# A change to a kernel

A Trainium2 kernel in Tile. Each change is traced through the code before it is run; then its result is given, and at the end why.

## The inputs

From the reference program:

~~~python
D_MODEL = 1024
BATCH = 1
SEQ = 256
DEPTH = 1
D_MIX = D_MODEL
ATT_WIDTH = D_MIX // 2
POOL_WIDTH = D_MIX - ATT_WIDTH
HEAD_DIM = 64
N_HEADS = ATT_WIDTH // HEAD_DIM
IDX_HEADS = 4
IDX_DIM = 64
IDX_ROPE_DIM = 32
INDEX_TOPK = 256
POOL_WINDOWS = (2, 4, 8, 16)
N_POOL_GROUPS = len(POOL_WINDOWS)
POOL_CH = POOL_WIDTH // N_POOL_GROUPS
D_FF = 2816
ROPE_THETA = 10000.0
NORM_EPS = 1e-6
Q_BLOCK = 128
IN_SPLITS = (ATT_WIDTH, ATT_WIDTH, ATT_WIDTH, IDX_HEADS * IDX_DIM, IDX_DIM, IDX_HEADS, POOL_WIDTH)
IN_COLS = sum(IN_SPLITS)
CHUNK = 128
A_WIDTH = D_MODEL
A_HEADS = 8
A_HEAD_DIM = A_WIDTH // A_HEADS
B_WIDTH = D_MODEL
B_GROUPS = 16
B_GROUP_DIM = B_WIDTH // B_GROUPS
CONV_WIDTH = 3
D_FF_2 = ((8 * D_MODEL // 3 + 127) // 128) * 128
N_IN = 2 * A_WIDTH + 3 * B_WIDTH + 2 * D_MODEL
EPS = 1e-6
_drawn_inputs = setup_inputs
def setup_inputs(seed=0):
    out = dict(first_inputs(seed))
    for name, value in second_inputs(seed + 1).items():
        if name != "x":
            out[name + "_2"] = value
    return out
def setup_inputs(seed=0):
    import zlib
    import numpy as np
    out = dict(_drawn_inputs(seed))
    spreads = {}
    factors = {'ffn1_norm': 2.995,
     'q_norm': 8.0,
     'k_norm': 8.0,
     'ffn2_norm': 6.077,
     'sgu_norm_2': 36.528,
     'sgu_b_2': 33.128,
     'ffn2_norm_2': 29.32,
     'pool_scale': 3.932,
     'ffn1_norm_2': 8.0,
     'mix_norm_2': 4.77}
    for name, (base, spread) in spreads.items():
        noise = np.random.default_rng([zlib.crc32(name.encode()), seed]).standard_normal(out[name].shape)
        drawn = base * np.exp(spread * noise) if base else spread * noise
        out[name] = __import__('jax').numpy.asarray(drawn.astype(out[name].dtype))
    for name, factor in factors.items():
        out[name] = (out[name] * factor).astype(out[name].dtype)
    return out
~~~

## The kernel

This version passes the check below.

~~~python
from contextlib import ExitStack
import numpy as np
import concourse.bacc as bacc
import concourse.bass as bass
import concourse.tile as tile
from concourse import mybir
from concourse.bass_utils import run_bass_kernel_spmd
F32 = mybir.dt.float32
F32R = mybir.dt.float32r
AF = mybir.ActivationFunctionType
ALU = mybir.AluOpType
AX = mybir.AxisListType
PSUM = bass.MemoryType.PSUM
P = 128
T = 256
D = 1024
KD = D // P
FF = 2816
KF = FF // P
HD = 64
NH = 8
EPS = 1e-6
NORMS = ("ffn1_norm", "mix_norm", "ffn2_norm", "ffn1_norm_2", "mix_norm_2", "ffn2_norm_2", "final_norm_2")
WINDOWS = (2, 4, 8, 16)
TOPK = 64
NEG = -3.0e38
TAKEN = -3.3e38
TAKEN_EDGE = -3.2e38
MASKED = -1.0e30
class Block:
    def __init__(self, ctx, tc, a, out):
        self.tc, self.nc, self.a, self.out = tc, tc.nc, a, out
        pool = lambda name, bufs, **k: ctx.enter_context(tc.tile_pool(name=name, bufs=bufs, **k))
        self.const = pool("const", 1)
        self.raw = pool("raw", 3)
        self.wsp = pool("wsp", 6)
        self.big = pool("big", 1)
        self.work = pool("work", 2)
        self.small = pool("small", 4)
        self.psum = pool("psum", 8, space=PSUM)
    def ps(self, shape=(P, 512)):
        return self.psum.tile(list(shape), F32, tag="ps", name="ps")
    def part(self, raw):
        n = raw.shape[1]
        hi = self.wsp.tile([P, 1024], F32R, tag="whi", name="whi")[:, :n]
        lo = self.wsp.tile([P, 1024], F32R, tag="wlo", name="wlo")[:, :n]
        self.split(hi, lo, raw)
        return hi, lo
    def weights(self, src, cuts=(0, 1024, 2048)):
        raw = self.raw.tile([P, 2048], F32, tag="raw", name="raw")
        self.nc.sync.dma_start(raw[:, : src.shape[1]], src)
        return [(c, e, self.part(raw[:, c:e])) for c, e in zip(cuts, cuts[1:])]
    def at(self, w, col, n=P):
        c, _, x = next(p for p in w if p[0] <= col and col + n <= p[1])
        return tuple(y[:, col - c : col - c + n] for y in x)
    def split(self, hi, lo, x):
        self.nc.scalar.activation(hi, x, AF.Copy)
        self.nc.vector.tensor_tensor(lo, x, hi.bitcast(F32), op=ALU.subtract)
    def mm3(self, ps, a, b, start, stop):
        mm = self.nc.tensor.matmul
        mm(ps, lhsT=a[0], rhs=b[0], start=start, stop=False)
        mm(ps, lhsT=a[0], rhs=b[1], start=False, stop=False)
        mm(ps, lhsT=a[1], rhs=b[0], start=False, stop=stop)
    def mm(self, ps, a, b, start=True, stop=True):
        self.nc.tensor.matmul(ps, lhsT=a, rhs=b, start=start, stop=stop)
    def rsqrt(self, out, in_, scale):
        n = in_.shape[1]
        v = self.small.tile([P, 32], F32, tag="var", name="var")[:, :n]
        self.nc.vector.tensor_scalar(v, in_, scale, EPS, op0=ALU.mult, op1=ALU.add)
        self.nc.gpsimd.tensor_tensor(out, v, self.mhalf[:, :n], op=ALU.pow)
    def pair(self, x, s):
        return x[0][s], x[1][s]
    def feed(self, j, norm, squares=True):
        nc = self.nc
        x = self.X[:, j, :]
        if norm != "final_norm_2":
            g = self.gains[:, NORMS.index(norm) * KD + j :][:, :1]
            if j == 0:
                self.hT = [self.big.tile([P, KD, T], F32R, tag=f"hT{i}", name=f"hT{i}") for i in range(2)]
            hi, lo = self.hT[0][:, j, :], self.hT[1][:, j, :]
            nc.scalar.activation(hi, x, AF.Copy, scale=g)
            nc.vector.scalar_tensor_tensor(lo, x, g, hi.bitcast(F32), op0=ALU.mult, op1=ALU.subtract)
        if squares:
            self.squares(j)
    def squares(self, j):
        nc, x = self.nc, self.X[:, j, :]
        if j == 0:
            self.S = self.work.tile([P, T], F32, tag="S", name="S")
            nc.scalar.activation(self.S, x, AF.Square)
        else:
            sq = self.work.tile([P, T], F32, tag="sq", name="sq")
            nc.scalar.activation(sq, x, AF.Square)
            nc.vector.tensor_tensor(self.S, self.S, sq, op=ALU.add)
    def rstd(self):
        ps = self.ps()
        for t in range(2):
            self.mm(ps[:, t : t + 1], self.S[:, t * P : t * P + P], self.ones[:, :1])
        r = self.small.tile([P, 2], F32, tag="rstd", name="rstd")
        self.rsqrt(r, ps[:, :2], 1.0 / D)
        return r
    def spread(self, r):
        pr = self.ps()
        for t in range(2):
            dg = self.work.tile([P, P], F32, tag="dg", name="dg")
            self.nc.vector.tensor_scalar(dg, self.ident, r[:, t : t + 1], None, op0=ALU.mult)
            self.mm(pr[:, t * P : t * P + P], self.ones, dg)
        return pr[:, :T]
    def row(self, r):
        R = self.work.tile([P, T], F32, tag="R", name="R")
        self.nc.scalar.activation(R, self.spread(r), AF.Copy)
        return R
    def products(self, items, steps=(range(KD - 1), (KD - 1,))):
        for ks in steps:
            for ps, w, col in items:
                for k in ks:
                    self.mm3(ps[:, :T], self.at(w, col + k * P), self.pair(self.hT, (slice(None), k)), k == 0, k == KD - 1)
    def token_major(self, accs, src, n, c):
        w = self.weights(src[c], (0, 2 * n, 4 * n))
        for t in range(2):
            for kk in range(4):
                k = c * 4 + kk
                self.mm3(accs[t][:, :n], self.pair(self.hT, (slice(None), k, slice(t * P, t * P + P))),
                         self.at(w, kk * n, n), k == 0, k == KD - 1)
    def add(self, j, ps, scale):
        x = self.X[:, j, :]
        self.nc.vector.scalar_tensor_tensor(x, ps[:, :T], scale, x, op0=ALU.mult, op1=ALU.add)
    def cold_start(self, x, w_gu, norm, ps):
        nc = self.nc
        raw = self.raw.tile([P, 2, KD, P], F32, tag="raw", name="raw")
        src = w_gu.rearrange("p (m k c) -> p m k c", m=2, c=P)
        w = [self.wsp.tile([P, 2, KD // 2, P], F32R, tag=f"w{n}", name="w") for _ in range(2) for n in ("hi", "lo")]
        for k in range(0, KD, 2):
            s = slice(k, k + 2)
            nc.sync.dma_start(self.X[:, s, :], x[:, s, :])
            nc.sync.dma_start(raw[:, :, s, :], src[:, :, s, :])
            for i in s.start, s.start + 1:
                self.feed(i, norm, False)
            hi, lo = w[k // 4 * 2 : k // 4 * 2 + 2]
            s = slice(k % 4, k % 4 + 2)
            for m in range(2):
                self.split(hi[:, m, s, :], lo[:, m, s, :], raw[:, m, k : k + 2, :])
            for m in range(2):
                for i in range(k, k + 2):
                    self.mm3(ps[m][:, :T], (hi[:, m, i % 4, :], lo[:, m, i % 4, :]), self.pair(self.hT, (slice(None), i)),
                             i == 0, i == KD - 1)
        nc.sync.dma_start(self.ident, self.a["ident"])
        for j in range(KD):
            self.squares(j)
    def ffn(self, w_gu, w_d, following, x=None, meanwhile=None):
        nc = self.nc
        with self.tc.tile_pool(name="act", bufs=1) as pool:
            act = [pool.tile([P, KF, T], F32R, tag=f"act{i}", name=f"act{i}") for i in range(2)]
            held = []
            for j in range(KF):
                G, U = self.ps(), self.ps()
                if x is not None and j == 0:
                    self.cold_start(x, w_gu[0], "ffn1_norm", (G, U))
                else:
                    w = self.weights(w_gu[j])
                    self.products([(G, w, 0), (U, w, D)])
                if j == 4 and meanwhile:
                    meanwhile()
                held.append((j, G, U))
                if j == 0:
                    r = self.rstd()
                    continue
                if j == 1:
                    R = self.row(r)
                for i, G, U in held:
                    gn = self.work.tile([P, T], F32, tag="gn", name="gn")
                    nc.vector.tensor_tensor(gn, G[:, :T], R, op=ALU.mult)
                    un = self.work.tile([P, T], F32, tag="un", name="un")
                    nc.vector.tensor_tensor(un, U[:, :T], R, op=ALU.mult)
                    sg = self.work.tile([P, T], F32, tag="sg", name="sg")
                    nc.scalar.activation(sg, gn, AF.Silu)
                    pr = self.work.tile([P, T], F32, tag="pr", name="pr")
                    nc.vector.tensor_tensor(pr, un, sg, op=ALU.mult)
                    self.split(act[0][:, i, :], act[1][:, i, :], pr)
                held = []
            n = KF // 2
            for j in range(KD):
                ps = self.ps()
                for c in range(2):
                    w = self.weights(w_d[2 * j + c], (0, 6 * P, n * P))
                    for i in range(n):
                        k = c * n + i
                        self.mm3(ps[:, :T], self.at(w, i * P),
                                 self.pair(act, (slice(None), k)), k == 0, k == KF - 1)
                self.add(j, ps, 0.5)
                self.feed(j, following)
    def rope(self, dst, src, C, S, heads, half):
        nc = self.nc
        t1 = self.m1.tile([P, heads, 2 * half], F32, tag="rope1", name="rope1", bufs=2)
        nc.vector.tensor_tensor(t1, src, C[:, None, :].to_broadcast([P, heads, 2 * half]), op=ALU.mult)
        t2 = self.m1.tile([P, heads, 2 * half], F32, tag="rope2", name="rope2", bufs=2)
        for i in range(2):
            o, s = slice(i * half, i * half + half), slice(half - i * half, 2 * half - i * half)
            nc.vector.tensor_tensor(t2[:, :, o], src[:, :, s], S[:, None, o].to_broadcast([P, heads, half]), op=ALU.mult)
        nc.vector.tensor_tensor(dst, t1, t2, op=ALU.add)
    def mixer1_tables(self):
        nc, a, c1 = self.nc, self.a, self.c1
        load = lambda name, shape: self.load(c1, name, shape)
        cosq, sinq = load("cosq", [P, 2, 64]), load("sinq", [P, 2, 64])
        self.cosi, self.sini = load("cosi", [P, 2, 32]), load("sini", [P, 2, 32])
        self.causal, self.ncausal = load("causal", [P, 2, T]), load("ncausal", [P, 2, T])
        self.band, self.pw, self.pscale = load("band", [P, 4, 384]), load("pool_w", [P, 4, P]), load("pool_scale", [P, 4])
        self.tabs = {}
        for n in ("q", "k"):
            g = c1.tile([P, HD], F32, tag=f"{n}g", name=f"{n}g")
            nc.sync.dma_start(g, a[f"{n}_norm"].to_broadcast([P, HD]))
            C = c1.tile([P, 2, HD], F32, tag=f"{n}C", name=f"{n}C")
            S = c1.tile([P, 2, HD], F32, tag=f"{n}S", name=f"{n}S")
            nc.vector.tensor_tensor(C, cosq, g[:, None, :].to_broadcast([P, 2, HD]), op=ALU.mult)
            for i in range(2):
                o, s = slice(i * 32, i * 32 + 32), slice(32 - i * 32, 64 - i * 32)
                nc.vector.tensor_tensor(S[:, :, o], sinq[:, :, o], g[:, None, s].to_broadcast([P, 2, 32]), op=ALU.mult)
            self.tabs[n] = (C, S)
    def mixer1(self, following):
        nc, a = self.nc, self.a
        NI = 324
        order = [0, 2, 4, 6, 1, 3, 5, 7]
        accs = {}
        def products(name, c, n=512):
            if c == 0:
                accs[name] = [self.ps() for _ in range(2)]
            self.token_major(accs[name], a[f"w_{name}"], n, c)
        products("idx", 0, NI)
        products("idx", 1, NI)
        rt = self.rstd()
        products("q", 0)
        rr = self.small.tile([P, 2], F32, tag="rr", name="rr")
        nc.vector.tensor_tensor(rr, rt, rt, op=ALU.mult)
        nc.vector.tensor_scalar(rr, rr, 1.0 / HD, None, op0=ALU.mult)
        qiT, wi = [], []
        kiT = self.m1.tile([P, T], F32, tag="kiT", name="kiT")
        for t in range(2):
            r, pi = rt[:, t : t + 1], accs["idx"][t]
            R = self.m1.tile([P, 6, HD], F32, tag="R", name="R", bufs=2)
            nc.scalar.activation(R[:, 0:5, :], pi[:, 0:320].rearrange("p (h d) -> p h d", d=HD), AF.Copy, scale=r)
            w = self.m1.tile([P, 4], F32, tag="wi", name="wi", bufs=2)
            nc.vector.tensor_scalar(w, pi[:, 320:324], r, 0.5 * HD ** -0.5, op0=ALU.mult, op1=ALU.mult)
            wi.append(w)
            self.rope(R[:, 0:5, 0:32], R[:, 0:5, 0:32], self.cosi[:, t, :], self.sini[:, t, :], 5, 16)
            nc.vector.tensor_copy(R[:, 5, :], R[:, 4, :])
            pt = self.ps((P, 3, P))
            for i in range(3):
                nc.tensor.transpose(pt[:, i, :], R[:, 2 * i : 2 * i + 2, :].rearrange("p h d -> p (h d)"), self.ident)
            qT = self.m1.tile([P, 2, P], F32, tag="qiT", name="qiT", bufs=2)
            nc.scalar.activation(qT, pt[:, 0:2, :], AF.Copy)
            nc.scalar.activation(kiT[:, t * P : t * P + P], pt[:, 2, :], AF.Copy)
            qiT.append(qT)
        products("q", 1)
        left = []
        for t in range(2):
            n = P * (t + 1)
            acc = self.m1.tile([P, T], F32, tag="score", name="score", bufs=2)[:, :n]
            for h in range(4):
                s = slice((h % 2) * HD, (h % 2) * HD + HD)
                pr = self.ps()
                self.mm(pr[:, :n], qiT[t][s, h // 2, :], kiT[s, :n])
                rel = self.m1.tile([P, T], F32, tag="rel", name="rel", bufs=2)[:, :n]
                nc.scalar.activation(rel, pr[:, :n], AF.Relu)
                if h == 0:
                    nc.scalar.activation(acc, rel, AF.Copy, scale=wi[t][:, 0:1])
                else:
                    nc.vector.scalar_tensor_tensor(acc, rel, wi[t][:, h : h + 1], acc, op0=ALU.mult, op1=ALU.add)
            nc.vector.tensor_tensor(acc, acc, self.causal[:, t, :n], op=ALU.min)
            left.append(acc)
        def take(t, rounds):
            for _ in range(rounds):
                m8 = self.small.tile([P, 8], F32, tag="m8", name="m8")
                nc.vector.max(m8, left[t])
                new = self.m1.tile([P, T], F32, tag=f"left{t}", name="left", bufs=2)[:, : left[t].shape[1]]
                nc.vector.match_replace(new, m8, left[t], TAKEN)
                left[t] = new
        rounds = TOPK // 8
        take(0, rounds)
        products("k", 0)
        take(1, rounds // 2)
        def heads(n):
            rs, ros = [], []
            for t in range(2):
                src = accs[n][t].rearrange("p (h d) -> p h d", d=HD)
                ss = self.small.tile([P, NH], F32, tag="ss8", name="ss8")
                for h in range(NH):
                    sq = self.m1.tile([P, HD], F32, tag="sqh", name="sqh", bufs=2)
                    nc.scalar.activation(sq, src[:, h, :], AF.Square, accum_out=ss[:, h : h + 1])
                r = self.small.tile([P, NH], F32, tag=f"r8{n}", name="r8")
                self.rsqrt(r, ss, rr[:, t : t + 1])
                ro = self.m1.tile([P, NH, HD], F32, tag="ro", name="ro", bufs=2)
                self.rope(ro, src, self.tabs[n][0][:, t, :], self.tabs[n][1][:, t, :], NH, 32)
                nc.vector.tensor_scalar(r, r, rt[:, t : t + 1], HD ** -0.5 if n == "q" else 1.0, op0=ALU.mult, op1=ALU.mult)
                if n == "k":
                    for h in range(NH):
                        nc.scalar.activation(ro[:, h, :], ro[:, h, :], AF.Copy, scale=r[:, h : h + 1])
                rs.append(r)
                ros.append(ro)
            return rs, ros
        def turn(n, ros):
            dT = self.m1.tile([P, 4, T], F32, tag=f"{n}T", name=f"{n}T")
            for t in range(2):
                pt = self.ps((P, 4, P))
                for i in range(4):
                    nc.tensor.transpose(pt[:, i, :], ros[t][:, 2 * i : 2 * i + 2, :].rearrange("p h d -> p (h d)"), self.ident)
                nc.scalar.activation(dT[:, :, t * P : t * P + P], pt, AF.Copy)
            return dT
        rq, ros = heads("q")
        products("k", 1)
        take(1, rounds - rounds // 2)
        bias = []
        for t in range(2):
            n = P * (t + 1)
            b = self.m1.tile([P, T], F32, tag="bias", name="bias", bufs=2)[:, :n]
            nc.vector.scalar_tensor_tensor(b, left[t], TAKEN_EDGE, self.ncausal[:, t, :n], op0=ALU.is_gt, op1=ALU.max)
            nc.vector.tensor_scalar(b, b, MASKED, None, op0=ALU.mult)
            bias.append(b)
        qT = turn("q", ros)
        def values(n):
            v = self.m1.tile([P, 2, 512], F32, tag=f"{n}s", name=f"{n}s")
            for t in range(2):
                nc.scalar.activation(v[:, t, :], accs[n][t], AF.Copy, scale=rt[:, t : t + 1])
            return v
        _, ros = heads("k")
        products("v", 0)
        products("v", 1)
        kT = turn("k", ros)
        V = values("v")
        products("u", 0)
        Es, sums = [], []
        for t in range(2):
            n = P * (t + 1)
            per = 512 // n
            L = self.m1.tile([P, NH, n], F32, tag=f"L{t}", name="L")
            mx = self.small.tile([P, NH], F32, tag="mx", name="mx")
            for h0 in range(0, NH, per):
                pl = self.ps((P, per, n))
                for i in range(per):
                    h = order[h0 + i]
                    s = slice((h % 2) * HD, (h % 2) * HD + HD)
                    self.mm(pl[:, i, :], qT[s, h // 2, t * P : t * P + P], kT[s, h // 2, :n])
                    nc.vector.tensor_tensor_reduce(L[:, h0 + i, :], pl[:, i, :], bias[t], 1.0, NEG, ALU.add, ALU.max, mx[:, h0 + i : h0 + i + 1])
            for i in range(2):
                m = mx[:, 4 * i : 4 * i + 4]
                nc.vector.scalar_tensor_tensor(m, m, -1.0, rq[t][:, i::2], op0=ALU.mult, op1=ALU.mult)
            sm = self.small.tile([P, NH], F32, tag="sm", name="sm")
            for h in range(NH):
                nc.scalar.activation(L[:, h, :], L[:, h, :], AF.Exp, bias=mx[:, h : h + 1],
                                     scale=rq[t][:, order[h] : order[h] + 1], accum_out=sm[:, h : h + 1])
            Es.append(L)
            sums.append(sm)
        products("u", 1)
        U = values("u")
        mT = [self.big.tile([P, KD, T], F32R, tag=f"mT{i}", name=f"mT{i}") for i in range(2)]
        pls = []
        for g in range(4):
            pp = self.ps()
            c = slice(g * P, g * P + P)
            self.mm(pp[:, :T], U[:, 0, c], self.band[:, g, 0:T], True, False)
            self.mm(pp[:, P:T], U[:, 1, c], self.band[:, g, T : T + P], False, True)
            pl = self.m1.tile([P, T], F32, tag="pl", name="pl", bufs=2)
            nc.scalar.activation(pl, pp[:, :T], AF.Copy)
            pls.append(pl)
            if g:
                self.pooled(mT, g - 1, pls)
        self.pooled(mT, 3, pls)
        def project(half, c):
            w = self.weights(a["w_out"][2 * half + c])
            for jj in range(4):
                ps = self.ps()
                for i in range(4):
                    self.mm3(ps[:, :T], self.at(w, (jj * 4 + i) * P), self.pair(mT, (slice(None), 4 * half + i)), i == 0, i == 3)
                self.add(4 * c + jj, ps, 1.0)
                if half == 0:
                    self.feed(4 * c + jj, following)
        def attend(t):
            E = Es[t]
            rc = self.small.tile([P, 4, 2], F32, tag="rc", name="rc")
            nc.vector.reciprocal(rc.rearrange("p i j -> p j i"), sums[t].rearrange("p (j i) -> p j i", i=4))
            rc = rc.rearrange("p i j -> p (i j)")
            ET = self.big.tile([P, NH * (t + 1), P], F32, tag=f"hT{t}", name="ET")
            blocks = [(h, b) for h in range(NH) for b in range(t + 1)]
            for i0 in range(0, len(blocks), 4):
                pt = self.ps((P, 4, P))
                for i in range(4):
                    h, b = blocks[i0 + i]
                    nc.tensor.transpose(pt[:, i, :], E[:, h, b * P : b * P + P], self.ident)
                nc.scalar.activation(ET[:, i0 : i0 + 4, :], pt, AF.Copy)
            po = self.ps((P, NH, HD))
            for h in range(NH):
                hd = order[h]
                for b in range(t + 1):
                    self.mm(po[:, hd, :], ET[:, h * (t + 1) + b, :], V[:, b, hd * HD : hd * HD + HD], b == 0, b == t)
            O = self.m1.tile([P, NH, HD], F32, tag="ro", name="O", bufs=2)
            nc.vector.tensor_tensor(O, po, rc[:, :, None].to_broadcast([P, NH, HD]), op=ALU.mult)
            return O
        def out(t, O):
            pt = self.ps((P, 4, P))
            for i in range(4):
                nc.tensor.transpose(pt[:, i, :], O[:, 2 * i : 2 * i + 2, :].rearrange("p h d -> p (h d)"), self.ident)
            s = (slice(None), slice(0, 4), slice(t * P, t * P + P))
            self.split(mT[0][s], mT[1][s], pt)
        O0 = attend(0)
        project(1, 0)
        out(0, O0)
        O1 = attend(1)
        project(1, 1)
        out(1, O1)
        project(0, 0)
        project(0, 1)
    def pooled(self, mT, g, pls):
        p2 = self.ps()
        self.mm(p2[:, :T], self.pw[:, g, :], pls[g])
        hi, lo = mT[0][:, 4 + g, :], mT[1][:, 4 + g, :]
        scale = self.pscale[:, g : g + 1]
        self.nc.scalar.activation(hi, p2[:, :T], AF.Copy, scale=scale)
        self.nc.vector.scalar_tensor_tensor(lo, p2[:, :T], scale, hi.bitcast(F32), op0=ALU.mult, op1=ALU.subtract)
    def mixer2_tables(self):
        load = lambda name, shape: self.load(self.c2, name, shape)
        self.sw, self.sn, self.cw = load("sgu_w", [P, 8, P]), load("sgu_norm", [P, 8]), load("conv_w", [P, 8, 3])
        self.sb = self.c2.tile([P, 8, P], F32, tag="sb", name="sb")
        self.nc.sync.dma_start(self.sb.rearrange("p h q -> p (h q)"), self.a["sgu_b"].to_broadcast([P, D]))
    def mixer2(self, following):
        nc, a = self.nc, self.a
        sw, sn, cw, sb = self.sw, self.sn, self.cw, self.sb
        gv = self.m2.tile([P, 2, D], F32, tag="gv", name="gv")
        for h in range(2):
            pv = [self.ps() for _ in range(2)]
            for c in range(2):
                self.token_major(pv, a["w_v2"][2 * h : 2 * h + 2], 512, c)
            if h == 0:
                rt = self.rstd()
            for t in range(2):
                nc.scalar.activation(gv[:, t, h * 512 : h * 512 + 512], pv[t], AF.Gelu_apprx_tanh, scale=rt[:, t : t + 1])
        R = self.row(rt)
        R2 = self.m2.tile([P, T], F32, tag="R2", name="R2")
        nc.vector.tensor_tensor(R2, R, R, op=ALU.mult)
        for t in range(2):
            ss = self.small.tile([P, 2], F32, tag="ss", name="ss")
            for i in range(2):
                junk = self.m2.tile([P, 512], F32, tag="junk", name="junk", bufs=2)
                nc.scalar.activation(junk, gv[:, t, i * 512 : i * 512 + 512], AF.Square, accum_out=ss[:, i : i + 1])
            tot = self.small.tile([P, 1], F32, tag="tot", name="tot")
            nc.vector.tensor_tensor(tot, ss[:, 0:1], ss[:, 1:2], op=ALU.add)
            r = self.small.tile([P, 1], F32, tag="r1", name="r1")
            self.rsqrt(r, tot, 1.0 / D)
            nc.vector.tensor_scalar(gv[:, t, :], gv[:, t, :], r, None, op0=ALU.mult)
        def scaled(ps, by):
            x = self.work.tile([P, T], F32, tag="gn", name="gn")
            nc.vector.tensor_tensor(x, ps[:, :T], by, op=ALU.mult)
            return x
        ya = [self.m2.tile([P, KD, T], F32R, tag=f"ya{i}", name=f"ya{i}") for i in range(2)]
        for j in range(KD):
            if j % 2 == 0:
                w = self.weights(a["w_u2"][j // 2])
            pu = self.ps()
            self.products([(pu, w, (j % 2) * D)])
            u = self.work.tile([P, T], F32, tag="sg", name="u")
            nc.scalar.activation(u, scaled(pu, R), AF.Gelu_apprx_tanh)
            pg = self.ps((P, 2, P))
            for c in range(2):
                self.mm(pg[:, c, :], gv[:, c, j * P : j * P + P], sw[:, j, :])
            y = self.m2.tile([P, 2, P], F32, tag="y", name="y", bufs=2)
            nc.vector.scalar_tensor_tensor(y, pg, sn[:, j : j + 1], sb[:, j : j + 1, :].to_broadcast([P, 2, P]),
                                           op0=ALU.mult, op1=ALU.add)
            y = y.rearrange("p c q -> p (c q)")
            z = self.work.tile([P, T], F32, tag="pr", name="z")
            nc.vector.tensor_tensor(z, y, u, op=ALU.mult)
            self.split(ya[0][:, j, :], ya[1][:, j, :], z)
        yb = [self.m2.tile([P, KD, T], F32R, tag=f"yb{i}", name=f"yb{i}") for i in range(2)]
        for j in range(KD):
            w = self.weights(a["w_cx"][j])
            if j % 2 == 0:
                wb = self.weights(a["w_b2"][j // 2])
            pc, px, pb = self.ps(), self.ps(), self.ps()
            self.products([(pc, w, 0)])
            gc = scaled(pc, R2)
            self.products([(px, w, D)])
            tt = self.m2.tile([P, T + 2], F32, tag="tt", name="tt", bufs=2)
            nc.gpsimd.memset(tt[:, 0 : T + 2 : T + 1], 0.0)
            nc.vector.tensor_tensor(tt[:, 1 : T + 1], px[:, :T], gc, op=ALU.mult)
            cv = self.m2.tile([P, T], F32, tag="cv", name="cv", bufs=2)
            nc.vector.tensor_scalar(cv, tt[:, 0:T], cw[:, j, 0:1], None, op0=ALU.mult)
            for i in (1, 2):
                nc.vector.scalar_tensor_tensor(cv, tt[:, i : i + T], cw[:, j, i : i + 1], cv, op0=ALU.mult, op1=ALU.add)
            self.products([(pb, wb, (j % 2) * D)])
            z = self.work.tile([P, T], F32, tag="pr", name="z")
            nc.vector.tensor_tensor(z, scaled(pb, R), cv, op=ALU.mult)
            self.split(yb[0][:, j, :], yb[1][:, j, :], z)
        mT = [self.big.tile([P, KD, T], F32R, tag=f"mT{i}", name=f"mT{i}") for i in range(2)]
        for j in range(KD):
            wg = self.weights(a["w_g2"][j])
            wp = self.weights(a["w_p2"][j])
            parts = []
            for i, y in enumerate((ya, yb)):
                pg, py = self.ps(), self.ps()
                self.products([(pg, wg, i * D)])
                s = self.work.tile([P, T], F32, tag="sg", name="s")
                nc.scalar.activation(s, scaled(pg, R), AF.Sigmoid)
                self.tiles(py, wp, i * D, y)
                m = self.m2.tile([P, T], F32, tag=f"m{i}", name=f"m{i}", bufs=2)
                nc.vector.tensor_tensor(m, py[:, :T], s, op=ALU.mult)
                parts.append(m)
            z = self.work.tile([P, T], F32, tag="pr", name="z")
            nc.vector.tensor_tensor(z, parts[0], parts[1], op=ALU.add)
            self.split(mT[0][:, j, :], mT[1][:, j, :], z)
        for j in range(KD):
            if j % 2 == 0:
                w = self.weights(a["w_out_2"][j // 2])
            ps = self.ps()
            self.tiles(ps, w, (j % 2) * D, mT)
            self.add(j, ps, 1.0)
            self.feed(j, following)
    def tiles(self, ps, w, col, x):
        for k in range(KD):
            self.mm3(ps[:, :T], self.at(w, col + k * P), self.pair(x, (slice(None), k)), k == 0, k == KD - 1)
    def load(self, pool, name, shape):
        t = pool.tile(shape, F32, tag=name, name=name)
        self.nc.sync.dma_start(t, self.a[name])
        return t
    def run(self):
        nc, a, tc = self.nc, self.a, self.tc
        self.ones = self.const.tile([P, P], F32, name="ones")
        nc.gpsimd.memset(self.ones, 1.0)
        self.mhalf = self.const.tile([P, 32], F32, name="mhalf")
        nc.gpsimd.memset(self.mhalf, -0.5)
        first = self.small.tile([P, 1], F32, tag="tot", name="first")
        nc.scalar.activation(first, self.ones[:, :1], AF.Silu)
        self.X = self.const.tile([P, KD, T], F32, name="X")
        self.gains = self.load(self.const, "gains", [P, len(NORMS) * KD])
        self.ident = self.const.tile([P, P], F32, name="ident")
        with tc.tile_pool(name="c1", bufs=1) as self.c1:
            self.ffn(a["gu1"], a["d1"], "mix_norm", x=a["x"], meanwhile=self.mixer1_tables)
            with tc.tile_pool(name="m1", bufs=1) as self.m1:
                self.mixer1("ffn2_norm")
        self.ffn(a["gu2"], a["d2"], "ffn1_norm_2")
        with tc.tile_pool(name="c2", bufs=1) as self.c2:
            self.ffn(a["gu3"], a["d3"], "mix_norm_2", meanwhile=self.mixer2_tables)
            with tc.tile_pool(name="m2", bufs=1) as self.m2:
                self.mixer2("ffn2_norm_2")
        self.ffn(a["gu4"], a["d4"], "final_norm_2")
        R = self.spread(self.rstd())
        Y = self.big.tile([P, KD, T], F32, tag="mT0", name="Y")
        for j in range(KD):
            y = Y[:, j, :]
            g = self.gains[:, NORMS.index("final_norm_2") * KD + j :][:, :1]
            nc.vector.scalar_tensor_tensor(y, self.X[:, j, :], g, R, op0=ALU.mult, op1=ALU.mult)
            if j % 2:
                nc.sync.dma_start(self.out[:, j - 1 : j + 1, :], Y[:, j - 1 : j + 1, :])
def _constants():
    pos = np.arange(T, dtype=np.float32)
    def tables(half):
        inv = np.float32(10000.0) ** (-np.arange(half, dtype=np.float32) / np.float32(half))
        ang = pos[:, None] * inv[None, :].astype(np.float32)
        c, s = np.cos(ang).astype(np.float32), np.sin(ang).astype(np.float32)
        rows = lambda z: np.ascontiguousarray(z.reshape(2, P, 2 * half).transpose(1, 0, 2))
        return rows(np.concatenate([c, c], 1)), rows(np.concatenate([-s, s], 1))
    out = {"ident": np.eye(P, dtype=np.float32)}
    out["cosi"], out["sini"] = tables(16)
    out["cosq"], out["sinq"] = tables(32)
    seen = (np.arange(T)[None, :] <= np.arange(T)[:, None]).reshape(2, P, T).transpose(1, 0, 2)
    out["causal"] = np.where(seen, np.float32(-NEG), np.float32(NEG)).astype(np.float32)
    out["ncausal"] = np.where(seen, 0.0, 1.0).astype(np.float32)
    s, t = np.arange(T)[:, None], np.arange(T)[None, :]
    band = np.zeros((4, T, T), np.float32)
    for g, w in enumerate(WINDOWS):
        inside = (s <= t) & (s > t - w)
        band[g] = np.where(inside, np.float32(1.0) / np.minimum(t + 1, w).astype(np.float32), 0.0) - (s == t)
    out["band"] = np.concatenate([band[:, :P, :], band[:, P:, P:]], 2).transpose(1, 0, 2)
    return {k: np.ascontiguousarray(v, dtype=np.float32) for k, v in out.items()}
def _by_tile(*ws):
    parts = [w.reshape(KD, P, -1, P).transpose(2, 1, 0, 3) for w in ws]
    return np.stack(parts, 2).reshape(parts[0].shape[0], P, -1)
def _columns(w, k, n):
    w = w.reshape(w.shape[0] // P // k, k, P, D // P // n, n, P)
    return w.transpose(3, 0, 2, 4, 1, 5).reshape(-1, P, n * k * P)
def _by_rows(w, k):
    return w.reshape(-1, k, P, w.shape[1]).transpose(0, 2, 1, 3).reshape(-1, P, k * w.shape[1])
def _layout(i):
    i = {k: np.asarray(v) for k, v in i.items()}
    one = {k: (v[0] if k not in ("x", "final_norm_2") else v) for k, v in i.items()}
    out = {"x": i["x"][0].T.reshape(KD, P, T).transpose(1, 0, 2)}
    out["gu1"] = _by_tile(one["ffn1_w_gate"], one["ffn1_w_up"])
    out["gu2"] = _by_tile(one["ffn2_w_gate"], one["ffn2_w_up"])
    out["d1"], out["d2"] = _columns(one["ffn1_w_down"], KF // 2, 1), _columns(one["ffn2_w_down"], KF // 2, 1)
    for n, s in ((3, "1"), (4, "2")):
        w = one[f"ffn{s}_w_in_2"]
        out[f"gu{n}"] = _by_tile(w[:, :FF], w[:, FF:])
        out[f"d{n}"] = _columns(one[f"ffn{s}_w_out_2"], KF // 2, 1)
    w = one["w_in"]
    q, k, v, qi, ki, wi, u = np.split(w, np.cumsum([512, 512, 512, 256, 64, 4]), axis=1)
    out["w_idx"] = _by_rows(np.concatenate([qi, ki, wi], 1), 4)
    for n, m in (("q", q), ("k", k), ("v", v), ("u", u)):
        out[f"w_{n}"] = _by_rows(m, 4)
    out["w_out"] = np.concatenate([_columns(one["w_out"][:512], 4, 4), _columns(one["w_out"][512:], 4, 4)])
    out["pool_w"] = one["pool_w"].transpose(1, 0, 2)
    out["pool_scale"] = one["pool_scale"].reshape(4, P).T
    w = one["w_in_2"]
    u, v, gb, gc, xb, ga, gbb = np.split(w, 7, axis=1)
    out["w_v2"] = np.concatenate([_by_rows(v[:, :512], 4), _by_rows(v[:, 512:], 4)])
    pairs = lambda m: _by_tile(m).reshape(4, 2, P, D).transpose(0, 2, 1, 3).reshape(4, P, 2 * D)
    out["w_u2"], out["w_b2"] = pairs(u), pairs(gb)
    out["w_cx"] = _by_tile(gc, xb)
    out["w_g2"] = _by_tile(ga, gbb)
    out["w_p2"] = _by_tile(one["w_proj_a_2"], one["w_proj_b_2"])
    out["w_out_2"] = pairs(one["w_out_2"])
    out["sgu_w"] = one["sgu_w_2"].transpose(2, 0, 1)
    out["sgu_norm"] = one["sgu_norm_2"].reshape(8, P).T
    out["sgu_b"] = one["sgu_b_2"].reshape(1, D)
    out["conv_w"] = one["conv_w_2"].reshape(3, 8, P).transpose(2, 1, 0)
    out["gains"] = np.concatenate([one[n].reshape(KD, P).T for n in NORMS], 1)
    for n in ("q_norm", "k_norm"):
        out[n] = one[n].reshape(1, HD)
    return {k: np.ascontiguousarray(v) for k, v in out.items()}
def kernel(**inputs):
    arrays = {**_layout(inputs), **_constants()}
    nc = bacc.Bacc("TRN2", target_bir_lowering=False, num_devices=1)
    a = {n: nc.dram_tensor(f"in_{n}", v.shape, F32, kind="ExternalInput").ap() for n, v in arrays.items()}
    out = nc.dram_tensor("out", (P, KD, T), F32, kind="ExternalOutput").ap()
    with tile.TileContext(nc) as tc, ExitStack() as ctx:
        Block(ctx, tc, a, out).run()
    r = run_bass_kernel_spmd(nc, [{f"in_{n}": v for n, v in arrays.items()}], core_ids=[0])
    return np.ascontiguousarray(r.results[0]["out"].transpose(2, 1, 0)).reshape(1, T, D)
~~~

## The check

Each version is built for the chip and then run in the instruction-level simulator with its race detector on. The run must end, and the outputs must be finite and agree with the reference within bounds. A version can fail by a data race, a semaphore race, a deadlock, NaN or inf, wrong values, a read of memory that it has not written, or a refusal by the build. The simulator fills memory that was never written with NaN and refuses most reads of bytes that still belong to an earlier tile. Tile gives a tile its slot at its first write; tiles of one tag take their slots in the order in which the code first writes them, while other ready work may be reordered; a deadlock over slots is found when the kernel is built.

## Change 1, to the kernel above

~~~diff
--- before.py
+++ after.py
@@ -46,9 +46,11 @@
         lo = self.wsp.tile([P, 1024], F32R, tag="wlo", name="wlo")[:, :n]
         self.split(hi, lo, raw)
         return hi, lo
-    def weights(self, src, cuts=(0, 1024, 2048)):
+    def weights(self, src, cuts=(0, 1024, 2048), loads=1):
         raw = self.raw.tile([P, 2048], F32, tag="raw", name="raw")
-        self.nc.sync.dma_start(raw[:, : src.shape[1]], src)
+        n = src.shape[1] // loads
+        for i in range(loads):
+            self.nc.sync.dma_start(raw[:, i * n : i * n + n], src[:, i * n : i * n + n])
         return [(c, e, self.part(raw[:, c:e])) for c, e in zip(cuts, cuts[1:])]
     def at(self, w, col, n=P):
         c, _, x = next(p for p in w if p[0] <= col and col + n <= p[1])
@@ -73,8 +75,17 @@
     def feed(self, j, norm, squares=True):
         nc = self.nc
         x = self.X[:, j, :]
-        if norm != "final_norm_2":
-            g = self.gains[:, NORMS.index(norm) * KD + j :][:, :1]
+        g = self.gains[:, NORMS.index(norm) * KD + j :][:, :1]
+        if norm == "final_norm_2":
+            if squares:
+                self.squares(j)
+                squares = False
+            if j == 0:
+                self.final = [self.ps() for _ in range(4)]
+            xg = self.work.tile([P, T], F32, tag="gn", name="xg")
+            nc.scalar.activation(xg, x, AF.Copy, scale=g)
+            self.late = lambda: self.turn_back(j, xg)
+        else:
             if j == 0:
                 self.hT = [self.big.tile([P, KD, T], F32R, tag=f"hT{i}", name=f"hT{i}") for i in range(2)]
             hi, lo = self.hT[0][:, j, :], self.hT[1][:, j, :]
@@ -82,19 +93,24 @@
             nc.vector.scalar_tensor_tensor(lo, x, g, hi.bitcast(F32), op0=ALU.mult, op1=ALU.subtract)
         if squares:
             self.squares(j)
+    def turn_back(self, j, xg):
+        for t in range(2):
+            self.nc.tensor.transpose(self.final[2 * t + j // 4][:, j % 4 * P : j % 4 * P + P], xg[:, t * P : t * P + P], self.ident)
     def squares(self, j):
         nc, x = self.nc, self.X[:, j, :]
         if j == 0:
             self.S = self.work.tile([P, T], F32, tag="S", name="S")
             nc.scalar.activation(self.S, x, AF.Square)
         else:
-            sq = self.work.tile([P, T], F32, tag="sq", name="sq")
-            nc.scalar.activation(sq, x, AF.Square)
-            nc.vector.tensor_tensor(self.S, self.S, sq, op=ALU.add)
+            self.sq = self.work.tile([P, T], F32, tag="sq", name="sq")
+            nc.scalar.activation(self.sq, x, AF.Square)
+            if j < KD - 1:
+                nc.vector.tensor_tensor(self.S, self.S, self.sq, op=ALU.add)
     def rstd(self):
         ps = self.ps()
         for t in range(2):
-            self.mm(ps[:, t : t + 1], self.S[:, t * P : t * P + P], self.ones[:, :1])
+            for x in (self.S, self.sq):
+                self.mm(ps[:, t : t + 1], x[:, t * P : t * P + P], self.ones[:, :1], x is self.S, x is self.sq)
         r = self.small.tile([P, 2], F32, tag="rstd", name="rstd")
         self.rsqrt(r, ps[:, :2], 1.0 / D)
         return r
@@ -137,34 +153,35 @@
                 self.feed(i, norm, False)
             hi, lo = w[k // 4 * 2 : k // 4 * 2 + 2]
             s = slice(k % 4, k % 4 + 2)
-            for m in range(2):
-                self.split(hi[:, m, s, :], lo[:, m, s, :], raw[:, m, k : k + 2, :])
+            self.split(hi[:, :, s, :], lo[:, :, s, :], raw[:, :, k : k + 2, :])
             for m in range(2):
                 for i in range(k, k + 2):
                     self.mm3(ps[m][:, :T], (hi[:, m, i % 4, :], lo[:, m, i % 4, :]), self.pair(self.hT, (slice(None), i)),
                              i == 0, i == KD - 1)
-        nc.sync.dma_start(self.ident, self.a["ident"])
-        for j in range(KD):
-            self.squares(j)
     def ffn(self, w_gu, w_d, following, x=None, meanwhile=None):
         nc = self.nc
         with self.tc.tile_pool(name="act", bufs=1) as pool:
             act = [pool.tile([P, KF, T], F32R, tag=f"act{i}", name=f"act{i}") for i in range(2)]
-            held = []
+            held, first = [], 0 if x is None else 2
             for j in range(KF):
                 G, U = self.ps(), self.ps()
                 if x is not None and j == 0:
                     self.cold_start(x, w_gu[0], "ffn1_norm", (G, U))
                 else:
-                    w = self.weights(w_gu[j])
+                    w = self.weights(w_gu[j], loads=2 if j < first else 1)
                     self.products([(G, w, 0), (U, w, D)])
                 if j == 4 and meanwhile:
                     meanwhile()
                 held.append((j, G, U))
-                if j == 0:
+                if j == first:
+                    if x is not None:
+                        nc.sync.dma_start(self.ident, self.a["ident"])
+                        for i in range(KD):
+                            self.squares(i)
                     r = self.rstd()
+                if j <= first:
                     continue
-                if j == 1:
+                if held[0][0] == 0:
                     R = self.row(r)
                 for i, G, U in held:
                     gn = self.work.tile([P, T], F32, tag="gn", name="gn")
@@ -186,6 +203,9 @@
                         k = c * n + i
                         self.mm3(ps[:, :T], self.at(w, i * P),
                                  self.pair(act, (slice(None), k)), k == 0, k == KF - 1)
+                if self.late:
+                    self.late()
+                    self.late = None
                 self.add(j, ps, 0.5)
                 self.feed(j, following)
     def rope(self, dst, src, C, S, heads, half):
@@ -318,7 +338,10 @@
         def values(n):
             v = self.m1.tile([P, 2, 512], F32, tag=f"{n}s", name=f"{n}s")
             for t in range(2):
-                nc.scalar.activation(v[:, t, :], accs[n][t], AF.Copy, scale=rt[:, t : t + 1])
+                if n == "v":
+                    nc.scalar.activation(v[:, t, :], accs[n][t], AF.Copy, scale=rt[:, t : t + 1])
+                else:
+                    nc.vector.tensor_scalar(v[:, t, :], accs[n][t], rt[:, t : t + 1], None, op0=ALU.mult)
             return v
         _, ros = heads("k")
         products("v", 0)
@@ -338,6 +361,7 @@
                     h = order[h0 + i]
                     s = slice((h % 2) * HD, (h % 2) * HD + HD)
                     self.mm(pl[:, i, :], qT[s, h // 2, t * P : t * P + P], kT[s, h // 2, :n])
+                for i in range(per):
                     nc.vector.tensor_tensor_reduce(L[:, h0 + i, :], pl[:, i, :], bias[t], 1.0, NEG, ALU.add, ALU.max, mx[:, h0 + i : h0 + i + 1])
             for i in range(2):
                 m = mx[:, 4 * i : 4 * i + 4]
@@ -351,18 +375,27 @@
         products("u", 1)
         U = values("u")
         mT = [self.big.tile([P, KD, T], F32R, tag=f"mT{i}", name=f"mT{i}") for i in range(2)]
-        pls = []
-        for g in range(4):
-            pp = self.ps()
-            c = slice(g * P, g * P + P)
-            self.mm(pp[:, :T], U[:, 0, c], self.band[:, g, 0:T], True, False)
-            self.mm(pp[:, P:T], U[:, 1, c], self.band[:, g, T : T + P], False, True)
-            pl = self.m1.tile([P, T], F32, tag="pl", name="pl", bufs=2)
-            nc.scalar.activation(pl, pp[:, :T], AF.Copy)
-            pls.append(pl)
-            if g:
-                self.pooled(mT, g - 1, pls)
-        self.pooled(mT, 3, pls)
+        def means():
+            pls = []
+            for i in range(2):
+                pp = self.ps((P, 2, T))
+                for j in range(2):
+                    g = 2 * i + j
+                    c = slice(g * P, g * P + P)
+                    self.mm(pp[:, j, :], U[:, 0, c], self.band[:, g, 0:T], True, False)
+                    self.mm(pp[:, j, P:T], U[:, 1, c], self.band[:, g, T : T + P], False, True)
+                pl = self.m1.tile([P, 2, T], F32, tag="pl", name="pl", bufs=2)
+                nc.scalar.activation(pl, pp, AF.Copy)
+                pls.append(pl)
+            return pls
+        def pooled(pls):
+            for g in range(4):
+                p2 = self.ps()
+                self.mm(p2[:, :T], self.pw[:, g, :], pls[g // 2][:, g % 2, :])
+                hi, lo = mT[0][:, 4 + g, :], mT[1][:, 4 + g, :]
+                scale = self.pscale[:, g : g + 1]
+                nc.scalar.activation(hi, p2[:, :T], AF.Copy, scale=scale)
+                nc.vector.scalar_tensor_tensor(lo, p2[:, :T], scale, hi.bitcast(F32), op0=ALU.mult, op1=ALU.subtract)
         def project(half, c):
             w = self.weights(a["w_out"][2 * half + c])
             for jj in range(4):
@@ -372,11 +405,8 @@
                 self.add(4 * c + jj, ps, 1.0)
                 if half == 0:
                     self.feed(4 * c + jj, following)
-        def attend(t):
+        def turned(t):
             E = Es[t]
-            rc = self.small.tile([P, 4, 2], F32, tag="rc", name="rc")
-            nc.vector.reciprocal(rc.rearrange("p i j -> p j i"), sums[t].rearrange("p (j i) -> p j i", i=4))
-            rc = rc.rearrange("p i j -> p (i j)")
             ET = self.big.tile([P, NH * (t + 1), P], F32, tag=f"hT{t}", name="ET")
             blocks = [(h, b) for h in range(NH) for b in range(t + 1)]
             for i0 in range(0, len(blocks), 4):
@@ -384,7 +414,15 @@
                 for i in range(4):
                     h, b = blocks[i0 + i]
                     nc.tensor.transpose(pt[:, i, :], E[:, h, b * P : b * P + P], self.ident)
-                nc.scalar.activation(ET[:, i0 : i0 + 4, :], pt, AF.Copy)
+                if i0 % 8:
+                    nc.vector.tensor_copy(ET[:, i0 : i0 + 4, :], pt)
+                else:
+                    nc.scalar.activation(ET[:, i0 : i0 + 4, :], pt, AF.Copy)
+            return ET
+        def attend(t, ET):
+            rc = self.small.tile([P, 4, 2], F32, tag="rc", name="rc")
+            nc.vector.reciprocal(rc.rearrange("p i j -> p j i"), sums[t].rearrange("p (j i) -> p j i", i=4))
+            rc = rc.rearrange("p i j -> p (i j)")
             po = self.ps((P, NH, HD))
             for h in range(NH):
                 hd = order[h]
@@ -399,21 +437,18 @@
                 nc.tensor.transpose(pt[:, i, :], O[:, 2 * i : 2 * i + 2, :].rearrange("p h d -> p (h d)"), self.ident)
             s = (slice(None), slice(0, 4), slice(t * P, t * P + P))
             self.split(mT[0][s], mT[1][s], pt)
-        O0 = attend(0)
+        ET = turned(0)
+        pls = means()
+        O = attend(0, ET)
+        pooled(pls)
+        ET = turned(1)
         project(1, 0)
-        out(0, O0)
-        O1 = attend(1)
+        out(0, O)
+        O = attend(1, ET)
         project(1, 1)
-        out(1, O1)
+        out(1, O)
         project(0, 0)
         project(0, 1)
-    def pooled(self, mT, g, pls):
-        p2 = self.ps()
-        self.mm(p2[:, :T], self.pw[:, g, :], pls[g])
-        hi, lo = mT[0][:, 4 + g, :], mT[1][:, 4 + g, :]
-        scale = self.pscale[:, g : g + 1]
-        self.nc.scalar.activation(hi, p2[:, :T], AF.Copy, scale=scale)
-        self.nc.vector.scalar_tensor_tensor(lo, p2[:, :T], scale, hi.bitcast(F32), op0=ALU.mult, op1=ALU.subtract)
     def mixer2_tables(self):
         load = lambda name, shape: self.load(self.c2, name, shape)
         self.sw, self.sn, self.cw = load("sgu_w", [P, 8, P]), load("sgu_norm", [P, 8]), load("conv_w", [P, 8, 3])
@@ -525,6 +560,7 @@
         nc.gpsimd.memset(self.mhalf, -0.5)
         first = self.small.tile([P, 1], F32, tag="tot", name="first")
         nc.scalar.activation(first, self.ones[:, :1], AF.Silu)
+        self.late = None
         self.X = self.const.tile([P, KD, T], F32, name="X")
         self.gains = self.load(self.const, "gains", [P, len(NORMS) * KD])
         self.ident = self.const.tile([P, P], F32, name="ident")
@@ -538,14 +574,17 @@
             with tc.tile_pool(name="m2", bufs=1) as self.m2:
                 self.mixer2("ffn2_norm_2")
         self.ffn(a["gu4"], a["d4"], "final_norm_2")
-        R = self.spread(self.rstd())
-        Y = self.big.tile([P, KD, T], F32, tag="mT0", name="Y")
-        for j in range(KD):
-            y = Y[:, j, :]
-            g = self.gains[:, NORMS.index("final_norm_2") * KD + j :][:, :1]
-            nc.vector.scalar_tensor_tensor(y, self.X[:, j, :], g, R, op0=ALU.mult, op1=ALU.mult)
-            if j % 2:
-                nc.sync.dma_start(self.out[:, j - 1 : j + 1, :], Y[:, j - 1 : j + 1, :])
+        r = self.rstd()
+        self.late()
+        for t in range(2):
+            y = self.big.tile([P, D], F32, tag=f"mT{t}", name="y")
+            for h in range(2):
+                s = slice(h * 512, h * 512 + 512)
+                if h:
+                    nc.vector.tensor_scalar(y[:, s], self.final[2 * t + h], r[:, t : t + 1], None, op0=ALU.mult)
+                else:
+                    nc.scalar.activation(y[:, s], self.final[2 * t + h], AF.Copy, scale=r[:, t : t + 1])
+                nc.sync.dma_start(self.out[t * P : t * P + P, s], y[:, s])
 def _constants():
     pos = np.arange(T, dtype=np.float32)
     def tables(half):
@@ -615,8 +654,8 @@
     arrays = {**_layout(inputs), **_constants()}
     nc = bacc.Bacc("TRN2", target_bir_lowering=False, num_devices=1)
     a = {n: nc.dram_tensor(f"in_{n}", v.shape, F32, kind="ExternalInput").ap() for n, v in arrays.items()}
-    out = nc.dram_tensor("out", (P, KD, T), F32, kind="ExternalOutput").ap()
+    out = nc.dram_tensor("out", (T, D), F32, kind="ExternalOutput").ap()
     with tile.TileContext(nc) as tc, ExitStack() as ctx:
         Block(ctx, tc, a, out).run()
     r = run_bass_kernel_spmd(nc, [{f"in_{n}": v for n, v in arrays.items()}], core_ids=[0])
-    return np.ascontiguousarray(r.results[0]["out"].transpose(2, 1, 0)).reshape(1, T, D)
+    return r.results[0]["out"].reshape(1, T, D)
~~~

### Trace

1. Hunks in order.
- `weights`: new `loads`; one or two DMAs into tag "raw".
- `feed`, `turn_back`: for the last norm, four PSUM tiles `self.final`, `xg` under "gn", and a deferred `self.late`.
- `squares`, `rstd`: the last square stays in `self.sq`, and a second matmul adds it.
- `cold_start`: one split over both m; the ident load and squares leave.
- `ffn`: `first` is 2 when `x` is given; `rstd` and `row` move later; `self.late` is called after the down matmuls.
- mixer1: `values` uses VectorE for u; the logits loop is split; `means`/`pooled` are rewritten with "pl" as [P,2,T]; `turned` is separated from `attend`.
- `run`, `kernel`: output is token-major, y on tags mT0/mT1, `out` is (T, D).

2. `weights` with `loads=2`: the source has 2048 columns, so n = 1024, covering [0,1024) and [1024,2048). With `loads=1`, n is the full width, 1408 or 1296 included. Every byte read by `part` is written.

3. `squares` and `rstd`: j = 0 writes S, j = 1..6 add into it, and j = 7 only leaves `self.sq`. For each t, the S matmul has start true and stop false, and the sq matmul has start false and stop true. Does the t = 1 start damage column 0? In the Trainium skill on PSUM, `first_mm` clears bits over the bank, not data; column 0's group is already finished. The sum holds.

4. `cold_start`: `hi[:, :, s, :]` is [P,2,2,128], matching `raw[:, :, k:k+2, :]`. For k = 0, 2 the first hi/lo pair is filled, for k = 4, 6 the second. Each matmul at i reads plane i % 4, written in the same trip. Nothing is missed.

5. `ffn`, the first call: do the held tiles leave a bank for the later ones? Facts: `self.psum = pool("psum", 8, space=PSUM)`, and every `ps()` uses tag "ps" with a tile of at most 512 fp32, 2048 bytes, which is one bank. So eight slots exist, the whole PSUM.
- j = 0: `G, U = self.ps(), self.ps()` are written by `cold_start`; slots in use: 2. `held` has one entry; j <= 2, so `continue`.
- j = 1: G1, U1 are written by `products`; in use: 4; `continue`.
- j = 2: G2, U2; in use: 6. `if j == first` holds: ident is loaded, squares run, and `rstd` writes its tile; in use: 7. `rsqrt` reads that tile into `v`, after which it can be released. `if j <= first: continue`.
- j = 3: G3 and U3 are written by `products`; one takes the free slot and the other the slot of the `rstd` tile. In use: 8, namely G0, U0 through G3, U3. `held` has four entries.

6. Still j = 3: `if held[0][0] == 0: R = self.row(r)` runs next. `row` calls `spread`, whose `pr = self.ps()` is the first-written tile number ten: G0..U2 six, `rstd` one, G3 and U3 two, then `pr`. Its first write is `self.mm(pr[:, t * P : t * P + P], self.ones, dg)`.
It needs one of eight slots, all held by G0..U3.

7. Can any of those eight be released without `pr`? The only readers of G and U are `nc.vector.tensor_tensor(gn, G[:, :T], R, op=ALU.mult)` and the `un` line beside it. Both take R. R is written only by `nc.scalar.activation(R, self.spread(r), AF.Copy)`, which reads `pr`. So `pr` waits for a release of some G or U, that release waits for `gn` or `un`, these wait for R, and R waits for `pr`. The cycle closes.

8. Could reordering put `pr` before G3 or U3? Tiles of one tag get their slots at first write in code order, and the products of j = 3 precede `row` in code. So `pr` comes after U3 on every schedule. `meanwhile` at j = 4 has not been reached and frees nothing. In the version before, `row` ran at j = 1 with four banks held, leaving room. With `x` None, `first` is 0 and that arrangement remains; only the first call is caught.

9. Does the build refuse for space instead? "pl" grows by 2048 bytes. During mixer1, per partition with 32-byte padding: m1 62016, c1 16416, big 32768, raw 24576, wsp 49152, const 9568, work 15360, small 2048; total 211904. The usable space is about 212,800. It fits by about 900 bytes.

10. Mixer1 rest. `means`: one bank holds two groups, and the second group's start follows the end of the first; within a group the partial second matmul adds on columns P..T only. `pooled` reads `pls[g // 2][:, g % 2, :]`, both written. The PSUM readers on VectorE each take one PSUM tensor, so the two-PSUM-input limit is not met.
`turned(1)` writes tag hT1 after the last products("u", 1) read hT; `project(0, ·)` later takes fresh hT tiles after both ETs are read.

11. Last ffn: four `final` banks are held with the down-projection's `ps` rotating through the other four, and the final `rstd` takes one. For each j `self.late` is called before the next `feed` replaces it, and the last after `rstd`; each closure has its own `j` and `xg`. Transposes fill four 128-column parts of each bank, with nothing accumulating. The output slices have matching shapes [128,512].

12. Weighing: the slot cycle in the first `ffn` call is certain on every schedule and is met while slots are allocated at build, before anything runs. No data, space or value fault was found that precedes it. The forecast is that the build will report a deadlock over tag "ps" at the `pr` tile in `spread`.

Verdict before the run: it deadlocks (chance of passing: 3 in 100).

### Result

The version deadlocked.

~~~text
DeadlockException: Deadlock detected!
Tile ps_397 (needed by I-400, InstMatmult from kernel.py::67) is waiting for a slot of tag 'ps' (without tag= or offset=, a tile's tag is its name) of pool 'psum' (bufs=8); all of that tag's slots are held by ps_183, ps_184, ps_244, ps_245, ps_336, ps_337, ps_94, ps_95.
Tile whi_691 (needed by I-693, InstActivation from kernel.py::59) is waiting for a slot of tag 'whi' (without tag= or offset=, a tile's tag is its name) of pool 'wsp' (bufs=6); all of that tag's slots are held by whi_449, whi_453, whi_551, whi_555, whi_621, whi_625.
Tile raw_899 (needed by I-900, InstDMACopy from kernel.py::53) is waiting for a slot of tag 'raw' (without tag= or offset=, a tile's tag is its name) of pool 'raw' (bufs=3); all of that tag's slots are held by raw_689, raw_759, raw_829.
If the tiles on a line above must be live at the same time, raise bufs= for their tag or give some of them another tag.
  line 658, in kernel: with tile.TileContext(nc) as tc, ExitStack() as ctx:
~~~

## Trying a fix

Steps 5 to 7 found it: ps_397 is `pr`, and the eight holders ps_94 to ps_337 are G0 to U3. The whi_691 and raw_899 waits follow from that stall. A repair must let `row` run with a bank free, so `first` becomes 1.

~~~diff
--- before.py
+++ after.py
@@ -163,5 +163,5 @@
         with self.tc.tile_pool(name="act", bufs=1) as pool:
             act = [pool.tile([P, KF, T], F32R, tag=f"act{i}", name=f"act{i}") for i in range(2)]
-            held, first = [], 0 if x is None else 2
+            held, first = [], 0 if x is None else 1
             for j in range(KF):
                 G, U = self.ps(), self.ps()
@@ -169,5 +169,5 @@
                     self.cold_start(x, w_gu[0], "ffn1_norm", (G, U))
                 else:
-                    w = self.weights(w_gu[j], loads=2 if j < first else 1)
+                    w = self.weights(w_gu[j], loads=2 if 0 < j <= first else 1)
                     self.products([(G, w, 0), (U, w, D)])
                 if j == 4 and meanwhile:
~~~

Up to `pr` the first call now writes G0, U0, G1, U1, the `rstd` tile, G2, U2 and `pr`: eight tiles for eight slots, with no release needed. R then frees the held pairs. The split load stays at j = 1, and calls without `x` stay as they were. Space is unchanged, with about 900 bytes left in mixer1 by the trace's count. The remaining risk is a fault in the rewritten mixer1 or output that the deadlock hid. Chance of passing: 88 in 100.

The patched version passed the check.

The patch cures the fault: eight tiles of tag "ps", `pr` included, now fit before R exists, and the whole program passes, though not run on a chip. It gives up one trip of the delay: `rstd`, the ident load and the squares come at j = 1, and `row` at j = 2. The split load at j = 1 stays. No run tested the mixer1 and output hunks alone. No other printed call holds G and U that long.

## Why change 1 failed

`self.psum = pool("psum", 8, space=PSUM)` gives tag "ps" eight one-bank slots, served in order of first write. A tile that produces the scale must find a slot before the accumulators that wait for that scale fill them all. Before change 1 these lines were protected by `row` running at j = 1: G0, U0, the `rstd` tile, G1, U1 and `pr` are six tiles, even with nothing released.

On a chip. The build stops while the instructions are being ordered, so no program exists and nothing reaches a chip.

The trace in hindsight. The forecast was right, by the right cause. Steps 5 to 7 decided it. Recounted, step 9 gives 211904 bytes, about 900 below the usable space of about 212,800.

One side step is false. Step 11: "Four `final` banks are held with the down-projection's `ps` rotating through the other four". None is held before `turn_back` of j = 0, called in trip 1, and only two from then until `turn_back` of j = 4, called in trip 5, first writes `final[1]` and `final[3]`; four are held after that. The conclusion there survives.

The failing run settles the slot cycle, but mixer1 and the last `ffn` call were not run in that version. The patched version ran them with the rest of the change and passed, so no second fault was hidden behind the first under this check. No step rested on left-out lines.

To carry over. When a change delays the scale that PSUM accumulators wait for, count the accumulators held, in first-write order, up to the tile that produces the scale, and check that a slot of the same tag is left for it.
